# A change to a kernel

A Trainium2 kernel in Tile. Each change is traced through the code before it is run; then its result is given, and at the end why.

## The inputs

From the reference program:

~~~python
D_MODEL = 1024
BATCH = 1
SEQ = 1024
DEPTH = 2
GRID_W = 64
CTX_LEN = 256
HEAD_DIM = 64
ROPE_THETA = 10000.0
EPS = 1e-6
ATTN_SCALE = HEAD_DIM ** -0.5
Q_BLOCK = 128
ATT_WIDTH = D_MODEL // 2
ATT_HEADS = ATT_WIDTH // HEAD_DIM
ATT_KV_HEADS = ATT_HEADS // 4
ATT_GROUP = ATT_HEADS // ATT_KV_HEADS
ATT_KV_WIDTH = ATT_KV_HEADS * HEAD_DIM
POOL_WINDOWS = (2, 4, 8, 16)
POOL_WIDTH = D_MODEL // 4
POOL_GROUP_DIM = POOL_WIDTH // len(POOL_WINDOWS)
NA_WIDTH = D_MODEL // 4
NA_HEADS = NA_WIDTH // HEAD_DIM
NA_KH_MAX = 8
NA_KW = 16
MIX_WIDTH = ATT_WIDTH + POOL_WIDTH + NA_WIDTH
IN_SPLITS = (ATT_WIDTH, ATT_KV_WIDTH, ATT_KV_WIDTH, ATT_WIDTH,
             POOL_WIDTH, POOL_WIDTH,
             NA_WIDTH, NA_WIDTH, NA_WIDTH, NA_WIDTH)
IN_OFFSETS = tuple(int(o) for o in np.cumsum((0,) + IN_SPLITS))
IN_WIDTH = IN_OFFSETS[-1]
SPLIT_POINTS = IN_OFFSETS[1:-1]
kernel_name = "hybrid_parallel_heads_diffusion_block"
_drawn_inputs = setup_inputs
def setup_inputs(seed: int = 0) -> dict:
    key = jax.random.key(seed)
    ks = jax.random.split(key, 16)
    f32 = jnp.float32
    n = lambda k, shape: jax.random.normal(k, shape, f32)
    return {
        "x": n(ks[0], (BATCH, SEQ, D_MODEL)),
        "c": n(ks[1], (BATCH, D_MODEL)),
        "ctx": n(ks[2], (BATCH, CTX_LEN, D_MODEL)),
        "c_ctx": n(ks[3], (D_MODEL,)),
        "norm_gain": 1.0 + 0.02 * n(ks[4], (DEPTH, D_MODEL)),
        "w_mod": 0.5 * D_MODEL ** -0.5 * n(ks[5], (DEPTH, D_MODEL, 3 * D_MODEL)),
        "b_mod": 0.02 * n(ks[6], (DEPTH, 3 * D_MODEL)),
        "w_in": D_MODEL ** -0.5 * n(ks[7], (DEPTH, D_MODEL, IN_WIDTH)),
        "att_q_gain": 1.0 + 0.02 * n(ks[8], (DEPTH, HEAD_DIM)),
        "att_k_gain": 1.0 + 0.02 * n(ks[9], (DEPTH, HEAD_DIM)),
        "pool_w": POOL_GROUP_DIM ** -0.5 * n(ks[10], (DEPTH, len(POOL_WINDOWS), POOL_GROUP_DIM, POOL_GROUP_DIM)),
        "pool_scale": 1.0 + 0.02 * n(ks[11], (DEPTH, POOL_WIDTH)),
        "na_q_gain": 1.0 + 0.02 * n(ks[12], (DEPTH, HEAD_DIM)),
        "na_k_gain": 1.0 + 0.02 * n(ks[13], (DEPTH, HEAD_DIM)),
        "na_rpb": 0.1 * n(ks[14], (DEPTH, NA_HEADS, 2 * NA_KH_MAX - 1, 2 * NA_KW - 1)),
        "w_out": MIX_WIDTH ** -0.5 * n(ks[15], (DEPTH, MIX_WIDTH, D_MODEL)),
    }
def setup_inputs(seed=0):
    import zlib
    import numpy as np
    out = dict(_drawn_inputs(seed))
    spreads = {}
    factors = {'ctx': 5.203,
     'norm_gain': 8.0,
     'b_mod': 4.77,
     'att_q_gain': 8.0,
     'att_k_gain': 8.0,
     'pool_scale': 8.0,
     'na_q_gain': 8.0,
     'na_k_gain': 8.0,
     'na_rpb': 28.187}
    for name, (base, spread) in spreads.items():
        noise = np.random.default_rng([zlib.crc32(name.encode()), seed]).standard_normal(out[name].shape)
        drawn = base * np.exp(spread * noise) if base else spread * noise
        out[name] = __import__('jax').numpy.asarray(drawn.astype(out[name].dtype))
    for name, factor in factors.items():
        out[name] = (out[name] * factor).astype(out[name].dtype)
    return out
~~~

## The kernel

This version passes the check below. Parts that the changes do not touch are left out, as marked.

~~~python
from contextlib import ExitStack
import concourse.bass as bass
import concourse.tile as tile
from concourse import mybir
# ... lines 5 to 10 stand in the diff
PSUM = bass.MemoryType.PSUM
DRAM = bass.MemoryType.DRAM
P = 128
D = 1024
SEQ = 1024
CTX = 256
NT = SEQ + CTX
DEPTH = 2
KT = D // P
NTL = SEQ // P
NTT = NT // P
# ... lines 22 to 27 stand in the diff
RPB_H = 15 * 31
RPB_S = 2 * RPB_PAD + DEPTH * 4 * RPB_H
# ... lines 30 to 35 left out
class _Env:
    pass
# ... lines 38 to 58 left out
):
    nc = tc.nc
    PE, ACT, DVE, POOL, SP = nc.tensor, nc.scalar, nc.vector, nc.gpsimd, nc.sync
    def pool(name, bufs=1, space=None, side=None):
        kw = {}
        if space is not None:
            kw["space"] = space
        if space is not DRAM:
            kw["reuse_waits"] = "tile"
        if side is not None:
            kw["side"] = side
        return tc.tile_pool(name=name, bufs=bufs, **kw)
    ACT.preload_act_table_set("natural_log_exp_and_others")
    ctx.enter_context(tc.manual_schedule(engines={mybir.EngineType.PE}))
# ... lines 73 to 78 stand in the diff
    rpbd = dt_([64, RPB_S], "rpbd")
    xs = dt_([NTT, P, D], "xs")
    q1a = dt_([8, P, NT], "q1a", F32R)
# ... lines 82 to 86 left out
    agd = dt_([4, P, SEQ], "agd")
# ... lines 88 to 90 left out
    ident = const.tile([P, P], F32, name="ident")
    SP.dma_start(out=ident, in_=k_ident)
    ones = const.tile([P, 64], F32, name="ones")
# ... lines 94 to 97 left out
    SP.dma_start(out=cmask, in_=k_mask)
    hh = const.tile([P, KT, NT], F32R, name="hh")
    hl = const.tile([P, KT, NT], F32R, name="hl")
    cvec = const.tile([P, KT, 2], F32, name="cvec")
# ... lines 102 to 110 left out
        DVE.tensor_tensor(out=a, in0=y, in1=y, op=ALU.mult)
        DVE.scalar_tensor_tensor(out=a, in0=a, scalar=-0.5, in1=v, op0=ALU.mult, op1=ALU.mult)
        DVE.scalar_tensor_tensor(out=y, in0=a, scalar=1.5, in1=y, op0=ALU.add, op1=ALU.mult)
        return y
    def sigmoid(dst, src):
        ACT.activation(out=dst, in_=src, func=AF.Exp, scale=-1.0)
        ACT.activation(out=dst, in_=dst, func=AF.Ln, bias=onec)
        ACT.activation(out=dst, in_=dst, func=AF.Exp, scale=-1.0)
    craw = const.tile([P, KT, 2], F32, name="craw")
    SP.dma_start(out=craw[:, :, 0], in_=c[0].rearrange("(k p) -> p k", p=P))
# ... lines 121 to 153 stand in the diff
        SP.dma_start(out=g, in_=norm_gain[l].rearrange("(k p) -> p k", p=P))
        for v in range(2):
            SP.dma_start(out=bcol[:, l, v, :], in_=modd[l][v, 0:D].rearrange("(k p) -> p k", p=P))
            s = small.tile([P, KT], F32, tag="scol", name="scol")
# ... lines 158 to 183 stand in the diff
            dst = hh[:, k, t0 * P:t0 * P + w]
            ACT.activation(out=dst, in_=ps[:, :w], func=AF.Identity, scale=a, bias=b)
            tmp = hp.tile([P, 512], F32, name="htmp", bufs=2)
            POOL.tensor_scalar(out=tmp[:, :w], in0=dst.bitcast(F32), scalar1=1.0, scalar2=nb, op0=ALU.mult, op1=ALU.add)
            DVE.scalar_tensor_tensor(out=hl[:, k, t0 * P:t0 * P + w], in0=ps[:, :w], scalar=a, in1=tmp[:, :w],
                                     op0=ALU.mult, op1=ALU.subtract)
        return [lambda k=k: step(k) for k in range(KT)]
# ... lines 191 to 225 stand in the diff
            SP.dma_start(out=k2a[g, 0:64, :].bitcast(F32), in_=z1)
        SP.dma_start(out=rpbd[:, 0:RPB_PAD], in_=z[:, 0:RPB_PAD])
        SP.dma_start(out=rpbd[:, RPB_S - RPB_PAD:], in_=z[:, 0:RPB_PAD])
        SP.dma_start(out=rpbd[:, RPB_PAD:RPB_S - RPB_PAD],
                     in_=na_rpb.rearrange("l h a b -> (l h a b)").unsqueeze(0).to_broadcast([64, DEPTH * 4 * RPB_H]))
    for l in range(DEPTH):
        last = l == DEPTH - 1
        ntq = NTL if last else NTT
        chunks = ((0, 512), (512, 512)) if last else ((0, 512), (512, 512), (1024, 256))
# ... lines 235 to 263 stand in the diff
                a, b = hh[:, k, ts_], hl[:, k, ts_]
                PE.matmul(ps[:, :n], a, wh[:, off:off + n], start=(k == 0), stop=False)
                PE.matmul(ps[:, :n], a, wl[:, off:off + n], start=False, stop=False)
# ... lines 267 to 273 stand in the diff
                PE.matmul(ps[:, :n], wh[:, fs], hh[:, k, ts_], start=(k == 0), stop=False)
                PE.matmul(ps[:, :n], wh[:, fs], hl[:, k, ts_], start=False, stop=False)
                PE.matmul(ps[:, :n], wl[:, fs], hh[:, k, ts_], start=False, stop=(k == KT - 1))
            return ps
        def silu_to(dst, ps, n):
            s = wp.tile([P, 512], F32, name="sig", bufs=2)
            sigmoid(s[:, :n], ps)
# ... lines 281 to 287 stand in the diff
        L = ntok + (24 if last else 32)
        DVE.memset(zt[:, :, 0:8], 0.0)
        DVE.memset(zt[:, :, 8 + SEQ:24 + SEQ], 0.0)
        if not last:
            DVE.memset(zt[:, :, 24 + NT:32 + NT], 0.0)
        streams = [(0, 8, SEQ)] + ([] if last else [(SEQ, 24 + SEQ, CTX)])
        def pool_mix(f):
# ... lines 295 to 302 stand in the diff
                n = L - 2 * wid + 1
                POOL.tensor_tensor(out=nxt[:, :n], in0=cur[:, :n], in1=cur[:, wid:wid + n], op=ALU.add)
# ... lines 305 to 314 left out
        def pool_out(f, pl):
# ... lines 316 to 318 left out
                SP.dma_start(out=wbd[i * 64:(i + 1) * 64, i * 64:(i + 1) * 64], in_=pool_w[l, 2 * f + i])
# ... lines 320 to 348 stand in the diff
        pbx.close()
        W = load_w([(C_AK, 256), (C_NV, 256)])
# ... lines 351 to 357 stand in the diff
                g = ip.tile([P, 64], F32, name="g" + nm)
                SP.dma_start(out=g, in_=gain[l].unsqueeze(0).to_broadcast([P, 64]))
# ... lines 360 to 362 left out
                st = ip.tile([P, NTL, 64], F32, name="st" + nm)
# ... lines 364 to 382 left out
        def qk_norm(ps, nh, t, rope):
# ... lines 384 to 387 left out
            ss = small.tile([P, 8], F32, tag="qss", name="qss")
# ... lines 389 to 392 left out
            xn = ip.tile([P, 512], F32, name="qkn", bufs=3)
# ... lines 394 to 407 left out
            for a in range(2):
                for hf in range(2):
                    POOL.tensor_tensor(out=rv[:, :, a, hf, :], in0=xv[:, :, a, 1 - hf, :],
                                       in1=sv[:, a, hf, :].unsqueeze(1).to_broadcast([P, nh, 16]), op=ALU.mult)
# ... lines 412 to 418 stand in the diff
            lo = env.ip.tile([P, 4, P], F32R, name="qklo", bufs=3)
            ts_ = slice(t * P, (t + 1) * P)
# ... lines 421 to 439 left out
        for t in range(NTT):
            ps = proj_tok(W, t, 512)
            ACT.activation(out=av[:, t, :], in_=ps[:, 128:256], func=AF.Copy)
# ... lines 443 to 448 stand in the diff
        for t in range(ntq):
# ... lines 450 to 455 stand in the diff
        for t in range(NTT):
            if t < ntq:
                ps = proj_tok(W, t, 512)
# ... lines 459 to 464 stand in the diff
                lag.later(1, lambda xr=xr, t=t: qk_store(xr, 2, t, "k", env.gc["nk"], k1n, k2n))
            lag.tick()
        W = load_w([(C_AG, 512)])
# ... lines 468 to 479 left out
        gates += [lambda f=f, t0=t0, n=n: gate_feat(f, t0, n) for f in range(4) for t0, n in chunks[:2]]
        for g in gates[:2]:
# ... lines 482 to 492 stand in the diff
            T = ak_.tile([P, 14, 64], F32, name="ntab", bufs=2)
            I = ak_.tile([P, 10, 64], F32, name="itab", bufs=2)
# ... lines 495 to 499 left out
            ACT.activation(out=I, in_=T[:, 2:12], func=AF.Copy)
            POOL.memset(I[0:64, 8:10], NEG)
            POOL.memset(I[64:128, 0:1], NEG)
# ... lines 503 to 509 stand in the diff
            heads = (2 * pr, 2 * pr + 1)
# ... lines 511 to 517 left out
        for g in gates[2:]:
# ... lines 519 to 536 stand in the diff
            nl = nk * P
            base = 768 - nl
            nt = nk + 2
# ... lines 540 to 542 left out
            def scores(hi):
                if hi == 0:
                    st.gate = ap_.tile([P, P], F32, name="ngate", bufs=3)
                    SP.dma_start(out=st.gate, in_=gsrc)
# ... lines 547 to 553 stand in the diff
                    kc -= kbase
                    PE.matmul(S[:, o:o + n], q1, k1[:, kc:kc + n], start=True, stop=False)
                    PE.matmul(S[:, o:o + n], q2, k2[:, kc:kc + n], start=False, stop=True)
                m = small.tile([P, 1], F32, tag="m2", name="m2")
                DVE.reduce_max(out=m, in_=S[:, 768:1024], axis=AX.X)
                if nk:
                    m1 = small.tile([P, 1], F32, tag="m1", name="m1")
                    DVE.tensor_tensor_reduce(out=S[:, base:768], in0=S[:, base:768], in1=tabs[hi], scale=1.0, scalar=m,
                                             op0=ALU.add, op1=ALU.max, accum_out=m1)
# ... lines 563 to 569 stand in the diff
                DVE.reciprocal(out=r, in_=sm)
                DVE.tensor_scalar(out=st.rg[:, hi * 64:(hi + 1) * 64], in0=st.gate[:, hi * 64:(hi + 1) * 64], scalar1=r,
                                  scalar2=None, op0=ALU.mult)
# ... lines 573 to 602 stand in the diff
        for pr in range(2):
            for t in range(ntq):
                units.append(("n", pr, t))
# ... lines 606 to 611 left out
        def make_unit(kind, pr, t):
            if kind == "n":
# ... lines 614 to 617 left out
                cc = t // 4
                if cc not in cur["q"]:
                    cur["q"][cc] = [load_nq(2 * pr + hi, cc * 512, 512 if cc < 2 else 256) for hi in range(2)]
                qt = cur["q"][cc]
# ... lines 622 to 628 left out
                return pair_unit(t, 6 + pr, lambda hi: (qt[hi][:, ts_], qt[hi][:, ts_]), ks, 0,
                                 lambda hi, kt: nv[:, kt, (2 * pr + hi) * 64:(2 * pr + hi + 1) * 64], k0, nk, tb,
                                 ngd[t, :, pr * P:(pr + 1) * P])
            f, g = pr, pr // 2
            if cur.get("f") != f:
# ... lines 634 to 640 stand in the diff
                    SP.dma_start(out=t2[64:128, 1].bitcast(F32), in_=src[64:128, SEQ:NT].bitcast(F32))
                    cur["cq"].append(t2)
            cq = cur["cq"]
# ... lines 644 to 648 left out
        def gk(g):
# ... lines 650 to 657 stand in the diff
                fns[0](0)
            if p1:
                p1[1](0)
            if fns:
# ... lines 662 to 785 stand in the diff
                SP.dma_start(out=raw, in_=w_out[l, k * P:(k + 1) * P, :])
                oh = op.tile([P, D], F32R, name="woh", bufs=KT)
                ol = op.tile([P, D], F32R, name="wol", bufs=KT)
# ... lines 789 to 791 left out
            todo = []
            for t0, n in CHUNKS[:2] if last else CHUNKS:
                gb = op.tile([P, D], F32, name="gateb", bufs=1)
                SP.dma_start(out=gb, in_=modd[l][0 if t0 < NTL else 1, 2 * D:3 * D].unsqueeze(0).to_broadcast([P, D]))
                xts = []
                for i in range(n):
                    t = t0 + i
# ... lines 799 to 805 stand in the diff
                        for i2 in range(2):
                            cs = slice(i2 * 512, (i2 + 1) * 512)
                            PE.matmul(ps[:, i2, :], a, oh[:, cs], start=(k == 0), stop=False)
# ... lines 809 to 815 left out
                    elif t < NTL:
                        SP.dma_start(out=xs[t], in_=xt)
                    xts.append(xt)
                    for s in todo[:4]:
# ... lines 820 to 828 stand in the diff
    t = np.arange(SEQ)
# ... lines 830 to 839 left out
    c0 = np.clip(col - 8, 0, 48)
# ... lines 841 to 852 left out
def kernel(**inputs):
# ... lines 854 to 860 left out
    for name in _INS:
        a = _np.ascontiguousarray(inputs[name])
        arrays[f"in_{name}_dram"] = a
        args.append(nc.dram_tensor(f"in_{name}_dram", a.shape, _mybir.dt.from_np(a.dtype), kind="ExternalInput").ap())
    for name, a in _constants().items():
        arrays[f"in_{name}_dram"] = a
        args.append(nc.dram_tensor(f"in_{name}_dram", a.shape, _mybir.dt.from_np(a.dtype), kind="ExternalInput").ap())
    for i, (shape, dtype) in enumerate(_OUTS):
        dt = _mybir.dt.from_np(_np.dtype(dtype))
        args.append(nc.dram_tensor(f"out_{i}_dram", shape, dt, kind="ExternalOutput").ap())
# ... lines 871 to 875 left out
~~~

## The check

Each version is built for the chip and then run in the instruction-level simulator with its race detector on. The run must end, and the outputs must be finite and agree with the reference within bounds. A version can fail by a data race, a semaphore race, a deadlock, NaN or inf, wrong values, a read of memory that it has not written, or a refusal by the build. The simulator fills memory that was never written with NaN and refuses most reads of bytes that still belong to an earlier tile. Tile gives a tile its slot at its first write; tiles of one tag take their slots in the order in which the code first writes them, while other ready work may be reordered; a deadlock over slots is found when the kernel is built.

## Change 1, to the kernel above

~~~diff
--- before.py
+++ after.py
@@ -5,6 +5,7 @@
 from concourse._compat import with_exitstack
 F32 = mybir.dt.float32
 F32R = mybir.dt.float32r
+BF16 = mybir.dt.bfloat16
 AF = mybir.ActivationFunctionType
 ALU = mybir.AluOpType
 AX = mybir.AxisListType
@@ -22,6 +23,7 @@
 HD = 64
 EPS = 1e-6
 NEG = -1e30
+PB = 8
 C_AQ, C_AK, C_AG, C_BZ, C_NQ, C_NV, C_NG = 0, 512, 768, 1280, 1792, 2304, 2560
 POOL_W = (2, 4, 8, 16)
 RPB_PAD = 64
@@ -73,6 +75,15 @@
     dram = ctx.enter_context(pool("dram", 1, DRAM))
     const = ctx.enter_context(pool("const"))
     small = ctx.enter_context(pool("small", 4))
+    pss = ctx.enter_context(pool("pss", 2, PSUM))
+    pst = ctx.enter_context(pool("pst", 3, PSUM))
+    pso = ctx.enter_context(pool("pso", 1, PSUM))
+    def ps_pair(name):
+        return pss.tile([P, 1024], F32, tag="s2", name=name)
+    def ps_one(name):
+        return pst.tile([P, 512], F32, tag="t", name=name)
+    def ps_acc(name):
+        return pso.tile([P, 512], F32, tag="o", name=name)
     def dt_(shape, name, dt=F32):
         return dram.tile(shape, dt, name=name)
     modd = [dt_([2, 3 * D], f"modd{l}") for l in range(DEPTH)]
@@ -121,33 +132,26 @@
     SP.dma_start(out=craw[:, :, 1], in_=c_ctx.rearrange("(k p) -> p k", p=P))
     sigmoid(cvec, craw)
     DVE.tensor_tensor(out=cvec, in0=cvec, in1=craw, op=ALU.mult)
-    def mod_part(l, c0, nch, wpool, pspool, wbufs):
+    def mod_part(l, c0, wpool, wbufs):
         st = _Env()
-        w = nch * 512
-        def begin():
-            st.b = wpool.tile([1, w], F32, name="bmod")
-            SP.dma_start(out=st.b, in_=b_mod[l, c0:c0 + w].unsqueeze(0))
-            st.ps = pspool.tile([P, 512], F32, tag="b1", name="ps_mod")
         def step(k):
             if k == 0:
-                begin()
-            t = wpool.tile([P, w], F32, name="wmod", tag="wmod", bufs=wbufs)
-            SP.dma_start(out=t, in_=w_mod[l, k * P:(k + 1) * P, c0:c0 + w])
-            for n in range(nch):
-                PE.matmul(st.ps[32 * n:32 * n + 2, :], cvec[:, k, :], t[:, n * 512:(n + 1) * 512],
-                          start=(k == 0), stop=False)
+                st.b = wpool.tile([P, 256], F32, name="bmod")
+                for n in range(4):
+                    SP.dma_start(out=st.b[32 * n:32 * n + 2],
+                                 in_=b_mod[l, c0 + n * 256:c0 + (n + 1) * 256].unsqueeze(0).to_broadcast([2, 256]))
+                st.ps = ps_acc("ps_mod")
+            t = wpool.tile([P, D], F32, name="wmod", bufs=wbufs)
+            SP.dma_start(out=t, in_=w_mod[l, k * P:(k + 1) * P, c0:c0 + D])
+            for n in range(4):
+                PE.matmul(st.ps[32 * n:32 * n + 2, 0:256], cvec[:, k, :], t[:, n * 256:(n + 1) * 256],
+                          start=(k == 0), stop=(k == KT - 1))
             if k == KT - 1:
-                for n in range(nch):
-                    PE.matmul(st.ps[32 * n:32 * n + 2, :], ones[0:1, 0:2], st.b[:, n * 512:(n + 1) * 512],
-                              start=False, stop=True)
-                m = wpool.tile([P, 512], F32, name="msb")
-                for n in range(nch):
+                m = wpool.tile([P, 256], F32, name="msb")
+                for n in range(4):
                     r = slice(32 * n, 32 * n + 2)
-                    if n % 2:
-                        ACT.activation(out=m[r], in_=st.ps[r], func=AF.Copy)
-                    else:
-                        DVE.tensor_copy(m[r], st.ps[r])
-                    SP.dma_start(out=modd[l][:, c0 + n * 512:c0 + (n + 1) * 512], in_=m[r])
+                    DVE.tensor_tensor(out=m[r], in0=st.ps[r, 0:256], in1=st.b[r], op=ALU.add)
+                    SP.dma_start(out=modd[l][:, c0 + n * 256:c0 + (n + 1) * 256], in_=m[r])
         return [lambda k=k: step(k) for k in range(KT)]
     def mod_cols(l):
         g = small.tile([P, KT], F32, tag="gcol", name="gcol")
@@ -158,26 +162,30 @@
             SP.dma_start(out=s, in_=modd[l][v, D:2 * D].rearrange("(k p) -> p k", p=P))
             DVE.scalar_tensor_tensor(out=acol[:, l, v, :], in0=s, scalar=1.0, in1=g, op0=ALU.add, op1=ALU.mult)
             DVE.tensor_scalar(out=nbcol[:, l, v, :], in0=bcol[:, l, v, :], scalar1=-1.0, scalar2=None, op0=ALU.mult)
-    def h_norm(xts, hp):
+    def h_norm(xts, hp, keep):
         n = len(xts)
         ss = small.tile([P, 4], F32, tag="lnss", name="lnss")
-        xns = []
+        outs = []
         for i, xt in enumerate(xts):
-            xn = hp.tile([P, D], F32, name="xn", bufs=4)
-            ACT.activation(out=xn, in_=xt, func=AF.Square, accum_out=ss[:, i:i + 1])
-            xns.append(xn)
+            if keep:
+                o = hp.tile([P, D], F32, name="xn", bufs=4)
+                outs.append(o)
+            else:
+                o = hp.tile([P, D], BF16, name="sqx")
+                outs.append(xt)
+            ACT.activation(out=o, in_=xt, func=AF.Square, accum_out=ss[:, i:i + 1])
         vv = small.tile([P, 4], F32, tag="lnv", name="lnv")
         DVE.tensor_scalar(out=vv[:, :n], in0=ss[:, :n], scalar1=1.0 / D, scalar2=EPS, op0=ALU.mult, op1=ALU.add)
         y = rsqrt(vv[:, :n], n, "ln")
         for i, xt in enumerate(xts):
-            DVE.tensor_scalar(out=xns[i], in0=xt, scalar1=y[:, i:i + 1], scalar2=None, op0=ALU.mult)
-        return xns
-    def h_steps(l, t0, xns, hp, pspool):
+            DVE.tensor_scalar(out=outs[i], in0=xt, scalar1=y[:, i:i + 1], scalar2=None, op0=ALU.mult)
+        return outs
+    def h_steps(l, t0, xns, hp):
         n = len(xns)
         v = 0 if t0 < NTL else 1
         w = n * P
         def step(k):
-            ps = pspool.tile([P, 512], F32, tag="tp", name="ps_ht")
+            ps = ps_one("ps_ht")
             for i in range(n):
                 PE.transpose(ps[:, i * P:(i + 1) * P], xns[i][:, k * P:(k + 1) * P], ident)
             a, b, nb = acol[:, l, v, k:k + 1], bcol[:, l, v, k:k + 1], nbcol[:, l, v, k:k + 1]
@@ -191,35 +199,31 @@
     def x_rows(t):
         return x[0, t * P:(t + 1) * P, :] if t < NTL else ctx_in[0, (t - NTL) * P:(t - NTL + 1) * P, :]
     CHUNKS = ((0, 4), (4, 4), (8, 2))
-    pro = ExitStack()
-    pm = pro.enter_context(pool("pm"))
-    pmps = pro.enter_context(pool("pmps", 2, PSUM))
-    xns0 = []
-    for t0, n in CHUNKS:
-        xts = []
-        for i in range(n):
-            xt = pm.tile([P, D], F32, name="xt", bufs=4)
-            SP.dma_start(out=xt, in_=x_rows(t0 + i))
-            xts.append(xt)
-        if t0 == 0:
-            xns0.append(h_norm(xts, pm))
-            for s in mod_part(0, 0, 4, pm, pmps, 4):
+    wst = ExitStack()
+    wp = wst.enter_context(pool("wp0", side="right"))
+    pmx = ExitStack()
+    pm = pmx.enter_context(pool("pm", side="right"))
+    todo = []
+    with pool("pmw") as pmw:
+        for c0 in (0, D):
+            for s in mod_part(0, c0, pmw, 6):
                 s()
-            mod_cols(0)
-            h0 = h_steps(0, t0, xns0[0], pm, pmps)
-        else:
-            h0 = h_steps(0, t0, h_norm(xts, pm), pm, pmps)
-        for s in h0:
-            s()
-    for s in mod_part(0, 2 * D, 2, pm, pmps, 4):
-        s()
-    pro.close()
-    with pool("kz") as kz:
-        z = kz.tile([64, NT], F32, name="kzero")
+        mod_cols(0)
+        for t0, n in CHUNKS:
+            xts = []
+            for i in range(n):
+                xt = pm.tile([P, D], F32, name="xt", bufs=6)
+                SP.dma_start(out=xt, in_=x_rows(t0 + i))
+                xts.append(xt)
+            todo += h_steps(0, t0, h_norm(xts, pm, False), pm)
+        for _ in range(KT):
+            todo.pop(0)()
+    def emit_constants(kz):
+        z = kz.tile([64, NT], F32, name="kzero", tag="sa")
         DVE.memset(z, 0.0)
         for h in range(4):
             SP.dma_start(out=k2n[h, 0:64, :].bitcast(F32), in_=z)
-        z1 = kz.tile([64, NT], F32, name="kone")
+        z1 = kz.tile([64, NT], F32, name="kone", tag="sb")
         DVE.memset(z1, 0.0)
         DVE.memset(z1[0:1, :], 1.0)
         for g in range(2):
@@ -235,29 +239,40 @@
         lag = _Lag()
         env = _Env()
         lay = ExitStack()
+        acc = _Env()
+        acc.n = 0
         lp = lay.enter_context(pool(f"lay{l}"))
         av = lp.tile([P, NTT, 128], F32, name="av")
         nv = lp.tile([P, NTT, 256], F32, name="nv")
-        wst = ExitStack()
-        wp = wst.enter_context(pool(f"wp{l}", side="right"))
-        ips = wst.enter_context(pool(f"ips{l}", 4, PSUM))
+        if l:
+            wst = ExitStack()
+            wp = wst.enter_context(pool(f"wp{l}", side="right"))
+        def acc_tile(name):
+            if acc.n % 2 == 0:
+                acc.t = ps_pair(name)
+            acc.n += 1
+            return acc.t[:, (acc.n - 1) % 2 * 512:((acc.n - 1) % 2 + 1) * 512]
+        def fill(n=1):
+            for _ in range(n):
+                if todo:
+                    todo.pop(0)()
         def load_w(cols):
             n = sum(b for _, b in cols)
             tiles = []
             for k in range(KT):
-                raw = wp.tile([P, 512], F32, name="wraw", bufs=3)
+                raw = wp.tile([P, 512], F32, name="wraw", bufs=2)
                 o = 0
                 for c0, w in cols:
                     SP.dma_start(out=raw[:, o:o + w], in_=w_in[l, k * P:(k + 1) * P, c0:c0 + w])
                     o += w
-                wh = wp.tile([P, 512], F32R, name="wh", bufs=12)
-                wl = wp.tile([P, 512], F32R, name="wl", bufs=12)
+                wh = wp.tile([P, 512], F32R, name="wh", bufs=10)
+                wl = wp.tile([P, 512], F32R, name="wl", bufs=10)
                 ACT.activation(out=wh[:, :n], in_=raw[:, :n], func=AF.Copy)
                 DVE.tensor_tensor(out=wl[:, :n], in0=raw[:, :n], in1=wh[:, :n].bitcast(F32), op=ALU.subtract)
                 tiles.append((wh, wl))
             return tiles
         def proj_tok(W, t, n, off=0):
-            ps = ips.tile([P, 512], F32, tag="acc", name="ps_tok")
+            ps = acc_tile("ps_tok")
             ts_ = slice(t * P, (t + 1) * P)
             for k in range(KT):
                 wh, wl = W[k]
@@ -267,7 +282,7 @@
                 PE.matmul(ps[:, :n], b, wh[:, off:off + n], start=False, stop=(k == KT - 1))
             return ps
         def proj_feat(W, f, t0, n):
-            ps = ips.tile([P, 512], F32, tag="acc", name="ps_feat")
+            ps = acc_tile("ps_feat")
             fs, ts_ = slice(f * P, (f + 1) * P), slice(t0, t0 + n)
             for k in range(KT):
                 wh, wl = W[k]
@@ -281,7 +296,7 @@
             DVE.tensor_tensor(out=dst, in0=ps, in1=s[:, :n], op=ALU.mult)
         pbx = ExitStack()
         pb = pbx.enter_context(pool(f"pb{l}"))
-        pbs = pbx.enter_context(pool(f"pbs{l}", 2, PSUM))
+        env.pb = pb
         zt = pb.tile([P, 2, NT + 32], F32, name="zt")
         ub = pb.tile([P, 2, NT], F32, name="ub")
         ntok = SEQ if last else NT
@@ -295,8 +310,8 @@
             icnt = pb.tile([P, NT], F32, name="icnt", bufs=1)
             SP.dma_start(out=icnt[:, :ntok], in_=k_icnt[f, :, :ntok])
             z = zt[:, f]
-            sa = pb.tile([P, NT + 32], F32, name="sa")
-            sb = pb.tile([P, NT + 32], F32, name="sb")
+            sa = pb.tile([P, NT + 32], F32, name="sa", tag="sa")
+            sb = pb.tile([P, NT + 32], F32, name="sb", tag="sb")
             pl = pb.tile([P, NT], F32, name="pl")
             cur, nxt, wid = z, sa, 1
             for g in range(2 * f + 2):
@@ -320,29 +335,40 @@
             psc = pb.tile([P, 1], F32, name="psc", bufs=2)
             SP.dma_start(out=psc, in_=pool_scale[l, f * P:(f + 1) * P].unsqueeze(1))
             for t0, n in chunks:
-                ps = pbs.tile([P, 512], F32, tag="b1", name="ps_pb")
+                ps = ps_one("ps_pb")
                 PE.matmul(ps[:, :n], wbd, pl[:, t0:t0 + n], start=True, stop=True)
                 DVE.scalar_tensor_tensor(out=ub[:, f, t0:t0 + n], in0=ps[:, :n], scalar=psc, in1=ub[:, f, t0:t0 + n],
                                          op0=ALU.mult, op1=ALU.mult)
                 SP.dma_start(out=upd[f, :, t0:t0 + n], in_=ub[:, f, t0:t0 + n])
         W = load_w([(C_BZ, 512)])
-        for f in range(2):
-            for t0, n in chunks:
-                o = t0 + (8 if t0 < SEQ else 24)
+        for t0, n in chunks:
+            for f in range(4):
                 ps = proj_feat(W, f, t0, n)
-                ACT.activation(out=zt[:, f, o:o + n], in_=ps[:, :n], func=AF.Copy)
+                if f < 2:
+                    o = t0 + (8 if t0 < SEQ else 24)
+                    ACT.activation(out=zt[:, f, o:o + n], in_=ps[:, :n], func=AF.Copy)
+                else:
+                    silu_to(ub[:, f - 2, t0:t0 + n], ps[:, :n], n)
+                fill(3)
+        if l == 0:
+            pmx.close()
+            modp = wst.enter_context(pool("modp", side="right"))
+            todo += mod_part(0, 2 * D, modp, 2)
+            for c0 in (0, D, 2 * D):
+                todo += mod_part(1, c0, modp, 2)
+            todo.append(lambda: mod_cols(1))
+        pb = pbx.enter_context(pool(f"pc{l}"))
+        if l == 0:
+            emit_constants(pb)
         pl = pool_mix(0)
-        for f in range(2):
-            for t0, n in chunks:
-                ps = proj_feat(W, 2 + f, t0, n)
-                silu_to(ub[:, f, t0:t0 + n], ps[:, :n], n)
         W = load_w([(C_NG, 256)])
         for t in range(ntq):
             ps = proj_tok(W, t, 256)
             g = wp.tile([P, 512], F32, name="gate", bufs=2)
             silu_to(g[:, :256], ps[:, :256], 256)
             SP.dma_start(out=ngd[t], in_=g[:, :256])
-            if t == 1:
+            fill()
+            if t == 3:
                 pool_out(0, pl)
                 pl = pool_mix(1)
         pool_out(1, pl)
@@ -351,7 +377,6 @@
         ipx = ExitStack()
         def open_ip():
             env.ip = ipx.enter_context(pool(f"ip{l}"))
-            env.ipt = ipx.enter_context(pool(f"ipt{l}", 2, PSUM))
             ip = env.ip
             env.tabs = {}
             for nm, gain, sc in (("k", att_k_gain, 1.0), ("q", att_q_gain, 0.125)):
@@ -412,7 +437,7 @@
             POOL.tensor_tensor(out=r[:, :w], in0=r[:, :w], in1=r2[:, :w], op=ALU.add)
             return r
         def qk_store(xr, np_, t, kind, gain, dst1, dst2=None):
-            ps = env.ipt.tile([P, 4, P], F32, tag="tp", name="ps_qk")
+            ps = ps_one("ps_qk").rearrange("p (a b) -> p a b", a=4)
             for i in range(np_):
                 PE.transpose(ps[:, i, :], xr[:, i * P:(i + 1) * P], ident)
             hi = env.ip.tile([P, 4, P], F32R, name="qkhi", bufs=3)
@@ -443,6 +468,7 @@
             ACT.activation(out=nv[:, t, :], in_=ps[:, 256:512], func=AF.Copy)
             lat = t < NTL
             xr = qk_norm(ps[:, 0:128], 2, t, "k" if lat else None)
+            fill()
             lag.later(1, lambda xr=xr, t=t, lat=lat: qk_store(xr, 1, t, "k", None if lat else env.gc["ak"], k1a, k2a))
             lag.tick()
         W = load_w([(C_AQ, 512)])
@@ -450,6 +476,7 @@
             ps = proj_tok(W, t, 512)
             lat = t < NTL
             xr = qk_norm(ps, 8, t, "q" if lat else None)
+            fill()
             lag.later(2, lambda xr=xr, t=t, lat=lat: qk_store(xr, 4, t, "q", None if lat else env.gc["aq"], q1a))
             lag.tick()
         W = load_w([(C_NQ, 512)])
@@ -459,6 +486,7 @@
                 xr = qk_norm(ps, 8, t, None)
                 lag.later(1, lambda xr=xr, t=t: qk_store(xr, 2, t, "q", env.gc["nq"], q1n))
                 lag.later(1, lambda xr=xr, t=t: qk_store(xr[:, 256:512], 2, t, "k", env.gc["nk"], k1n, k2n))
+                fill()
             else:
                 ps = proj_tok(W, t, 256, 256)
                 xr = qk_norm(ps[:, 0:256], 4, t, None)
@@ -482,11 +510,12 @@
             g()
             lag.tick()
         lag.flush()
+        fill(len(todo))
         ipx.close()
         attx = ExitStack()
         ak_ = attx.enter_context(pool(f"attk{l}"))
         def load_k(src):
-            t = ak_.tile([P, NT], F32R, name="kst", bufs=4)
+            t = ak_.tile([P, NT], F32R, name="kst", bufs=6)
             SP.dma_start(out=t.bitcast(F32), in_=src.bitcast(F32))
             return t
         def na_table(h):
@@ -503,7 +532,7 @@
             POOL.memset(I[64:128, 9:10], NEG)
             return T.rearrange("p a k -> p (a k)"), I.rearrange("p a k -> p (a k)")
         def load_nq(h, c0, n):
-            t = ak_.tile([P, 512], F32R, name="nq", bufs=6)
+            t = ak_.tile([P, 512], F32R, name="nq", tag="q", bufs=8)
             SP.dma_start(out=t[:, :n].bitcast(F32), in_=q1n[h, :, c0:c0 + n].bitcast(F32))
             return t
         def na_load(pr):
@@ -519,18 +548,13 @@
             g()
         wst.close()
         ap_ = attx.enter_context(pool(f"attp{l}", side="right"))
-        pro_ = ExitStack()
-        sps = pro_.enter_context(pool(f"nas{l}", 2, PSUM))
-        tps = pro_.enter_context(pool(f"nat{l}", 2, PSUM))
-        ops1 = pro_.enter_context(pool(f"nao{l}", 1, PSUM))
-        ops2 = pro_.enter_context(pool(f"nag{l}", 1, PSUM))
         def store_u(f, t0, n, u):
             dst = hh[:, f, t0:t0 + n]
             ACT.activation(out=dst, in_=u, func=AF.Copy)
             DVE.tensor_tensor(out=hl[:, f, t0:t0 + n], in0=u, in1=dst.bitcast(F32), op=ALU.subtract)
         for f in range(2):
             for t0, n in chunks:
-                u = ap_.tile([P, 512], F32, name="fin", bufs=6)
+                u = ap_.tile([P, 512], F32, name="fin", tag="fin", bufs=5)
                 SP.dma_start(out=u[:, :n], in_=upd[f, :, t0:t0 + n])
                 store_u(4 + f, t0, n, u[:, :n])
         def pair_unit(t, f, qs, ks, kbase, vs, k0, nk, tabs, gsrc):
@@ -547,7 +571,7 @@
                     st.rg = ap_.tile([P, P], F32, name="rg", bufs=3)
                 q1, q2 = qs(hi)
                 k1, k2 = ks[hi]
-                S = sps.tile([P, 1024], F32, tag="s2", name="ps_s")
+                S = ps_pair("ps_s")
                 segs = [(base, k0 * P, 512 - base), (512, k0 * P + 512 - base, 256)] if nk else []
                 segs.append((768, SEQ, 256))
                 for o, kc, n in segs:
@@ -563,7 +587,7 @@
                     m = m1
                 nm = small.tile([P, 1], F32, tag="nm", name="nm")
                 DVE.tensor_scalar(out=nm, in0=m, scalar1=-1.0, scalar2=None, op0=ALU.mult)
-                p = ap_.tile([P, 1024], F32, name="prob", bufs=7)
+                p = ap_.tile([P, 1024], F32, name="prob", tag="prob", bufs=PB)
                 sm = small.tile([P, 1], F32, tag="sm", name="sm")
                 ACT.activation(out=p[:, base:1024], in_=S[:, base:1024], func=AF.Exp, bias=nm, accum_out=sm)
                 r = small.tile([P, 1], F32, tag="rr", name="rr")
@@ -573,30 +597,27 @@
                 st.p[hi] = p
             def transposes(hi):
                 p = st.p[hi]
-                pt = ap_.tile([P, 1024], F32, name="probt", tag="prob", bufs=7)
-                for i0 in range(0, nt, 4):
-                    n = min(4, nt - i0)
-                    T = tps.tile([P, 512], F32, tag="t", name="ps_t")
-                    for i in range(n):
-                        o = base + (i0 + i) * P
-                        PE.transpose(T[:, i * P:(i + 1) * P], p[:, o:o + P], ident)
-                    if hi == 0 or i0:
-                        ACT.activation(out=pt[:, i0 * P:(i0 + n) * P], in_=T[:, :n * P], func=AF.Copy)
+                blocks = [p[:, base + i * P:base + (i + 1) * P] for i in range(nt)] + ([st.rg] if hi else [])
+                pt = ap_.tile([P, 1024], F32, name="probt", tag="prob", bufs=PB)
+                for i0 in range(0, len(blocks), 4):
+                    part = blocks[i0:i0 + 4]
+                    T = ps_one("ps_t")
+                    for i, b in enumerate(part):
+                        PE.transpose(T[:, i * P:(i + 1) * P], b, ident)
+                    o = pt[:, i0 * P:(i0 + len(part)) * P]
+                    if hi == 0 and i0 == 0:
+                        DVE.tensor_copy(o, T[:, :len(part) * P])
                     else:
-                        DVE.tensor_copy(pt[:, i0 * P:(i0 + n) * P], T[:, :n * P])
+                        ACT.activation(out=o, in_=T[:, :len(part) * P], func=AF.Copy)
                 st.pt[hi] = pt
             def values():
-                o_ps = ops1.tile([P, P], F32, tag="o", name="ps_o")
+                o_ps = ps_acc("ps_o")
                 for i, kt in enumerate(tiles):
                     for hi in range(2):
-                        PE.matmul(o_ps[hi * 64:(hi + 1) * 64, :], vs(hi, kt), st.pt[hi][:, i * P:(i + 1) * P],
+                        PE.matmul(o_ps[hi * 64:(hi + 1) * 64, 0:P], vs(hi, kt), st.pt[hi][:, i * P:(i + 1) * P],
                                   start=(i == 0), stop=(i == nt - 1))
-                g_ps = ops2.tile([P, P], F32, tag="g", name="ps_g")
-                PE.transpose(g_ps, st.rg, ident)
-                rgt = ap_.tile([P, P], F32, name="rgt", bufs=2)
-                ACT.activation(out=rgt, in_=g_ps, func=AF.Copy)
                 u = ap_.tile([P, P], F32, name="una", bufs=2)
-                DVE.tensor_tensor(out=u, in0=o_ps, in1=rgt, op=ALU.mult)
+                DVE.tensor_tensor(out=u, in0=o_ps[:, 0:P], in1=st.pt[1][:, nt * P:(nt + 1) * P], op=ALU.mult)
                 store_u(f, t * P, P, u)
             return scores, transposes, values
         units = []
@@ -634,7 +655,7 @@
                 cur["f"] = f
                 cur["cq"] = []
                 for hi in range(2):
-                    t2 = ap_.tile([P, 2, CTX], F32R, name="gq", bufs=8)
+                    t2 = ak_.tile([P, 2, CTX], F32R, name="cq", tag="q", bufs=8)
                     src = q1a[2 * f + hi]
                     SP.dma_start(out=t2[:, 0].bitcast(F32), in_=src[:, SEQ:NT].bitcast(F32))
                     DVE.memset(t2[0:64, 1].bitcast(F32), 0.0)
@@ -650,8 +671,88 @@
             if g not in gks:
                 gks[g] = (load_k(k1a[g]), load_k(k2a[g]))
             return gks[g]
+        def ga_unit(cc, g, pr):
+            f = 2 * g + pr
+            cs = slice(cc * 512, (cc + 1) * 512)
+            st = _Env()
+            st.q1, st.q2, st.mx = [None] * 2, [None] * 2, [None] * 2
+            st.p, st.acc = {}, [None] * 2
+            k1, k2 = gk(g)
+            def shift(i):
+                hi, j = divmod(i, 10)
+                if j == 0:
+                    src = q1a[2 * f + hi]
+                    for lst in (st.q1, st.q2):
+                        lst[hi] = ak_.tile([P, 512], F32R, name="gq", tag="q", bufs=8)
+                        SP.dma_start(out=lst[hi].bitcast(F32), in_=src[:, cs].bitcast(F32))
+                    st.mx[hi] = small.tile([P, 4, 3], F32, tag="gmx", name="gmx")
+                q1, mx = st.q1[hi], st.mx[hi]
+                S = ps_one("ps_m")
+                if j < 8:
+                    qt, half = divmod(j, 2)
+                    PE.matmul(S, q1[:, qt * P:(qt + 1) * P], k1[:, half * 512:(half + 1) * 512], start=True, stop=True)
+                    DVE.reduce_max(out=mx[:, qt, half:half + 1], in_=S, axis=AX.X)
+                    return
+                q0 = 2 * (j - 8)
+                for i in range(2):
+                    PE.matmul(S[:, i * 256:(i + 1) * 256], q1[:, (q0 + i) * P:(q0 + i + 1) * P], k1[:, SEQ:NT], start=True, stop=True)
+                DVE.reduce_max(out=mx[:, q0:q0 + 2, 2], in_=S.rearrange("p (a b) -> p a b", a=2), axis=AX.X)
+                if j < 9:
+                    return
+                nn = small.tile([P, 4], F32R, tag="gnn", name="gnn")
+                DVE.tensor_reduce(out=nn, in_=mx, op=ALU.max, axis=AX.X, negate=True)
+                for i in range(4):
+                    SP.dma_start(out=st.q2[hi][0:1, i * P:(i + 1) * P].bitcast(F32), in_=nn[:, i:i + 1].bitcast(F32))
+            def scores(hi, kp):
+                S = ps_pair("ps_st").rearrange("p (a b) -> p a b", a=2)
+                for i in range(2):
+                    kc = slice((2 * kp + i) * P, (2 * kp + i + 1) * P)
+                    PE.matmul(S[:, i, :], k1[:, kc], st.q1[hi], start=True, stop=False)
+                    PE.matmul(S[:, i, :], k2[:, kc], st.q2[hi], start=False, stop=True)
+                p = ap_.tile([P, 2, 512], F32, name="gp", tag="prob", bufs=PB)
+                ACT.activation(out=p, in_=S, func=AF.Exp)
+                st.p[hi, kp] = p
+                pf = p.rearrange("p a b -> p (a b)")
+                if kp == 1:
+                    st.acc[hi] = ap_.tile([P, 1024], F32, name="gacc", tag="prob", bufs=PB)
+                    POOL.tensor_tensor(out=st.acc[hi], in0=st.p[hi, 0].rearrange("p a b -> p (a b)"), in1=pf, op=ALU.add)
+                elif kp > 1:
+                    eng = DVE if kp == 4 else POOL
+                    eng.tensor_tensor(out=st.acc[hi], in0=st.acc[hi], in1=pf, op=ALU.add)
+                if kp == 4:
+                    DVE.tensor_tensor(out=st.acc[hi][:, 0:512], in0=st.acc[hi][:, 0:512], in1=st.acc[hi][:, 512:1024], op=ALU.add)
+            def values(kp, i):
+                if kp == 0 and i == 0:
+                    st.o = ps_acc("ps_go")
+                kt = 2 * kp + i
+                for hi in range(2):
+                    PE.matmul(st.o[hi * 64:(hi + 1) * 64, :], av[:, kt, g * 64:(g + 1) * 64], st.p[hi, kp][:, i, :],
+                              start=(kt == 0), stop=(kt == NTT - 1))
+                if kt == NTT - 1:
+                    st.osb = ap_.tile([P, 512], F32, name="gosb", tag="fin", bufs=5)
+                    ACT.activation(out=st.osb, in_=st.o, func=AF.Copy)
+            def finish():
+                s_ps = ps_one("ps_gs")
+                for hi in range(2):
+                    PE.matmul(s_ps[hi * 64:(hi + 1) * 64, :], ones, st.acc[hi][:, 0:512], start=True, stop=True)
+                gt = ap_.tile([P, 512], F32, name="ggate", tag="fin", bufs=5)
+                SP.dma_start(out=gt, in_=agd[f, :, cs])
+                r0 = ap_.tile([P, 512], F32, name="gr0", tag="fin", bufs=5)
+                ACT.activation(out=r0, in_=s_ps, func=AF.Ln)
+                ACT.activation(out=r0, in_=r0, func=AF.Exp, scale=-1.0)
+                t1 = ap_.tile([P, 512], F32, name="gt1", tag="fin", bufs=5)
+                DVE.tensor_tensor(out=t1, in0=s_ps, in1=r0, op=ALU.mult)
+                DVE.scalar_tensor_tensor(out=t1, in0=t1, scalar=-2.0, in1=r0, op0=ALU.add, op1=ALU.mult)
+                POOL.tensor_tensor(out=gt, in0=gt, in1=st.osb, op=ALU.mult)
+                DVE.scalar_tensor_tensor(out=t1, in0=t1, scalar=-1.0, in1=gt, op0=ALU.mult, op1=ALU.mult)
+                store_u(f, cc * 512, 512, t1)
+            return shift, scores, values, finish
+        gunits = [ga_unit(cc, g, pr) for cc in range(2) for g in range(2) for pr in range(2)]
+        NS = 20
+        shifts = [lambda i=i: gunits[0][0](i) for i in range(NS)]
         prev = [None, None]
-        for u in units + [None, None]:
+        nun = len(units)
+        for n, u in enumerate(units + [None, None]):
             fns = make_unit(*u) if u else None
             p1, p2 = prev
             if fns:
@@ -662,124 +763,44 @@
                 fns[0](1)
             if p1:
                 p1[1](1)
+            if n >= nun - 8:
+                for _ in range(2):
+                    shifts.pop(0)()
             if p2:
                 p2[2]()
             prev = [fns, p1]
-        pro_.close()
-        gax = ExitStack()
-        sps = gax.enter_context(pool(f"gas{l}", 2, PSUM))
-        mps = gax.enter_context(pool(f"gam{l}", 1, PSUM))
-        ops1 = gax.enter_context(pool(f"gao{l}", 1, PSUM))
-        ops2 = gax.enter_context(pool(f"gag{l}", 1, PSUM))
-        def ga_unit(cc, g, pr):
-            f = 2 * g + pr
-            cs = slice(cc * 512, (cc + 1) * 512)
-            st = _Env()
-            st.q1, st.q2, st.mx = [None] * 2, [None] * 2, [None] * 2
-            st.p, st.acc = {}, [None] * 2
-            k1, k2 = gk(g)
-            def shift(hi, j):
-                if j == 0:
-                    src = q1a[2 * f + hi]
-                    for lst in (st.q1, st.q2):
-                        lst[hi] = ap_.tile([P, 512], F32R, name="gq", bufs=8)
-                        SP.dma_start(out=lst[hi].bitcast(F32), in_=src[:, cs].bitcast(F32))
-                    st.mx[hi] = small.tile([P, 8], F32, tag="gmx", name="gmx")
-                q1, mx = st.q1[hi], st.mx[hi]
-                S = mps.tile([P, 1024], F32, tag="m", name="ps_m")
-                if j < 4:
-                    for i in range(2):
-                        PE.matmul(S[:, i * 512:(i + 1) * 512], q1[:, j * P:(j + 1) * P], k1[:, i * 512:(i + 1) * 512],
-                                  start=True, stop=True)
-                    DVE.reduce_max(out=mx[:, j:j + 1], in_=S, axis=AX.X)
-                    return
-                for i in range(4):
-                    PE.matmul(S[:, i * 256:(i + 1) * 256], q1[:, i * P:(i + 1) * P], k1[:, SEQ:NT], start=True, stop=True)
-                DVE.reduce_max(out=mx[:, 4:8], in_=S.rearrange("p (a b) -> p a b", a=4), axis=AX.X)
-                m = small.tile([P, 4], F32, tag="gm", name="gm")
-                DVE.tensor_tensor(out=m, in0=mx[:, 0:4], in1=mx[:, 4:8], op=ALU.max)
-                nn = small.tile([P, 4], F32R, tag="gnn", name="gnn")
-                DVE.tensor_scalar(out=nn, in0=m, scalar1=-1.0, scalar2=None, op0=ALU.mult)
-                for i in range(4):
-                    SP.dma_start(out=st.q2[hi][0:1, i * P:(i + 1) * P].bitcast(F32), in_=nn[:, i:i + 1].bitcast(F32))
-            def scores(hi, kp):
-                S = sps.tile([P, 2, 512], F32, tag="s2", name="ps_st")
-                for i in range(2):
-                    kc = slice((2 * kp + i) * P, (2 * kp + i + 1) * P)
-                    PE.matmul(S[:, i, :], k1[:, kc], st.q1[hi], start=True, stop=False)
-                    PE.matmul(S[:, i, :], k2[:, kc], st.q2[hi], start=False, stop=True)
-                p = ap_.tile([P, 2, 512], F32, name="gp", tag="prob", bufs=7)
-                ACT.activation(out=p, in_=S, func=AF.Exp)
-                st.p[hi, kp] = p
-                pf = p.rearrange("p a b -> p (a b)")
-                if kp == 1:
-                    st.acc[hi] = ap_.tile([P, 1024], F32, name="gacc", tag="prob", bufs=7)
-                    POOL.tensor_tensor(out=st.acc[hi], in0=st.p[hi, 0].rearrange("p a b -> p (a b)"), in1=pf, op=ALU.add)
-                elif kp > 1:
-                    eng = DVE if kp == 4 else POOL
-                    eng.tensor_tensor(out=st.acc[hi], in0=st.acc[hi], in1=pf, op=ALU.add)
-                if kp == 4:
-                    DVE.tensor_tensor(out=st.acc[hi][:, 0:512], in0=st.acc[hi][:, 0:512], in1=st.acc[hi][:, 512:1024], op=ALU.add)
-            def values(kp):
-                if kp == 0:
-                    st.o = ops1.tile([P, 512], F32, tag="o", name="ps_go")
-                for i in range(2):
-                    kt = 2 * kp + i
-                    for hi in range(2):
-                        PE.matmul(st.o[hi * 64:(hi + 1) * 64, :], av[:, kt, g * 64:(g + 1) * 64], st.p[hi, kp][:, i, :],
-                                  start=(kt == 0), stop=(kt == NTT - 1))
-                if kp == 4:
-                    st.osb = ap_.tile([P, 512], F32, name="gosb", tag="fin", bufs=6)
-                    ACT.activation(out=st.osb, in_=st.o, func=AF.Copy)
-            def finish():
-                s_ps = ops2.tile([P, 512], F32, tag="s", name="ps_gs")
-                for hi in range(2):
-                    PE.matmul(s_ps[hi * 64:(hi + 1) * 64, :], ones, st.acc[hi][:, 0:512], start=True, stop=True)
-                gt = ap_.tile([P, 512], F32, name="ggate", tag="fin", bufs=6)
-                SP.dma_start(out=gt, in_=agd[f, :, cs])
-                r0 = ap_.tile([P, 512], F32, name="gr0", tag="fin", bufs=6)
-                ACT.activation(out=r0, in_=s_ps, func=AF.Ln)
-                ACT.activation(out=r0, in_=r0, func=AF.Exp, scale=-1.0)
-                t1 = ap_.tile([P, 512], F32, name="gt1", tag="fin", bufs=6)
-                DVE.tensor_tensor(out=t1, in0=s_ps, in1=r0, op=ALU.mult)
-                DVE.scalar_tensor_tensor(out=t1, in0=t1, scalar=-2.0, in1=r0, op0=ALU.add, op1=ALU.mult)
-                POOL.tensor_tensor(out=gt, in0=gt, in1=st.osb, op=ALU.mult)
-                DVE.scalar_tensor_tensor(out=t1, in0=t1, scalar=-1.0, in1=gt, op0=ALU.mult, op1=ALU.mult)
-                store_u(f, cc * 512, 512, t1)
-            return shift, scores, values, finish
-        gunits = [ga_unit(cc, g, pr) for cc in range(2) for g in range(2) for pr in range(2)]
-        for hi in range(2):
-            for j in range(5):
-                gunits[0][0](hi, j)
+        while shifts:
+            shifts.pop(0)()
         nu = len(gunits)
         for i in range(nu):
             shift, scores, values, finish = gunits[i]
             pv = gunits[i - 1] if i else None
             nx = gunits[i + 1] if i + 1 < nu else None
             for kp in range(5):
+                m = [lambda a=4 * kp + b: nx[0](a) for b in range(4)] if nx else [lambda: None] * 4
+                lagv = None
+                if kp:
+                    lagv = lambda h, kp=kp: values(kp - 1, h)
+                elif pv:
+                    lagv = lambda h: pv[2](4, h)
                 scores(0, kp)
-                if nx:
-                    nx[0](2 * kp // 5, 2 * kp % 5)
-                if kp:
-                    values(kp - 1)
-                elif pv:
-                    pv[2](4)
+                m[0]()
+                if lagv:
+                    lagv(0)
+                m[1]()
                 scores(1, kp)
-                if nx:
-                    nx[0]((2 * kp + 1) // 5, (2 * kp + 1) % 5)
+                m[2]()
+                if lagv:
+                    lagv(1)
+                m[3]()
                 if kp == 2 and pv:
                     pv[3]()
-        gunits[-1][2](4)
+        gunits[-1][2](4, 0)
+        gunits[-1][2](4, 1)
         gunits[-1][3]()
-        gax.close()
         attx.close()
         lay.close()
-        if not last:
-            with pool(f"pm{l}") as wp2, pool(f"pmps{l}", 2, PSUM) as pp:
-                for s in mod_part(l + 1, 0, 4, wp2, pp, 4) + mod_part(l + 1, 2 * D, 2, wp2, pp, 4):
-                    s()
-                mod_cols(l + 1)
-        with pool(f"op{l}") as op, pool(f"ops{l}", 2, PSUM) as ops, pool(f"opt{l}", 2, PSUM) as opt:
+        with pool(f"op{l}") as op:
             wo = []
             for k in range(KT):
                 raw = op.tile([P, D], F32, name="woraw", bufs=2)
@@ -799,7 +820,7 @@
                     ts_ = slice(t * P, (t + 1) * P)
                     xt = op.tile([P, D], F32, name="xr", bufs=5)
                     SP.dma_start(out=xt, in_=x_rows(t) if l == 0 else xs[t])
-                    ps = ops.tile([P, 2, 512], F32, tag="y", name="ps_y")
+                    ps = ps_pair("ps_y").rearrange("p (a b) -> p a b", a=2)
                     for k in range(KT):
                         oh, ol = wo[k]
                         a, b = hh[:, k, ts_], hl[:, k, ts_]
@@ -820,9 +841,10 @@
                         s()
                     todo = todo[4:]
                 if not last:
-                    todo += h_steps(l + 1, t0, h_norm(xts, op), op, opt)
+                    todo += h_steps(l + 1, t0, h_norm(xts, op, True), op)
             for s in todo:
                 s()
+            todo = []
 def _constants():
     import numpy as np
     ident = np.eye(P, dtype=np.float32)
~~~

### Trace

1. The hunks, in order.
- Header: `BF16`, `PB = 8`.
- Shared PSUM pools `pss` (2 × [P,1024]), `pst` (3 × [P,512]) and `pso` (1 × [P,512]).
- `mod_part`: 1024 columns as 4 × 256 in four quadrants of `ps_acc`, bias by a DVE add.
- `h_norm(keep)`: BF16 `sqx`, in-place scaling of `xt`. `h_steps` uses `ps_one`.
- Prologue: `wp0` and `pm` on the right, `pmw` on the left, `todo`. `emit_constants` uses tags "sa" and "sb".
- Layer: `acc_tile` halves, `fill`, `wraw` 3→2, `wh`/`wl` 12→10, `modp` inside `wst`, pool `pc{l}`.
- `qk_store` on `ps_one`. `kst` 4→6; `nq`, `cq` and `gq` share tag "q" with 8 slots in `ak_`; `fin` 5; `prob` 8.
- `transposes`/`values`: `st.rg` becomes an extra transposed block.
- `ga_unit` moved before the unit loop, with 20 shift steps per unit and split values.
- Output projection on `ps_pair`; `todo = []`.

2. PSUM total. `pss` takes 2 × 4096 B = 4 banks, `pst` 3, `pso` 1. That is 8 of 8, and no other PSUM pool remains in the printed lines. It closes.

3. `mod_part`. Does one group's start clear another's bits? Outputs are `st.ps[32 * n:32 * n + 2, 0:256]`, one quadrant each. The Trainium skill's page PSUM — Partial Sum Buffer says that a start clears the bank over only the quadrants written, so n = 0..3 are independent. The bias DMA writes exactly rows 32n, 32n+1, the rows `st.b[r]` reads. The add has one PSUM input and one SBUF input. Good.

4. `xt` has 6 slots for 10 tiles. xt6 and xt7 (chunk 1) wait for xt0 and xt1, last read by chunk 0's transposes. Those depend only on chunk 0's norm and on `mod_cols(0)`, and precede chunk 1's transposes on PE. After them four slots are free, which serves xt6 to xt9. No cycle.

5. `todo` before `pmx.close()`. There are 24 steps and 8 are popped at once, leaving 16. The first token chunk runs f = 0..3 with `fill(3)`, 12 steps, so the 8 of tokens 512..1023 are done before the second chunk reads `hh`. The rest drain by its second f. When `pm` closes nothing of it is pending.

6. Constants. z (tag "sa") and z1 (tag "sb") are written by memset and read by DMA, then `pool_mix` takes those slots. The later `sa` tile waits for the DMA reads. It closes.

7. `acc_tile`: two halves of one pair are two different banks, since 512 fp32 fill a bank. Each projection starts in its own bank. Closed.

8. `transposes`: hi = 1 has nt + 1 blocks, at most 8, so `pt` of 1024 columns holds them. `values` reads `st.pt[1][:, nt * P:(nt + 1) * P]`, which was written. One PSUM input remains in the multiply.

9. `gmx` [P,4,3]: j = 0..7 writes columns 0 and 1 for qt 0..3; j = 8 and 9 write column 2 for rows 0..1 and 2..3. All 12 entries are written before `tensor_reduce`. The F32R result is stored as a max, not a sum.

10. SBUF, by phase, bytes per partition. Always present: `hh` and `hl`, 8 × 1280 × 4 = 40960 each, 81920; `ident` 512; `ones` 256. Together 82688, without the small tiles. `lay`: `av` 5120 + `nv` 10240 = 15360. `wp`: 2 + 10 + 10 + 2 (`sig`) + 2 (`gate`) = 26 × 2048 = 53248. `modp`: 2 × 4096 + 1024 + 1024 = 10240.
- With `pm` (24576 + 2048 + 4096 = 30720) and `pb` (10496 + 10240 = 20736): 82688 + 15360 + 53248 + 30720 + 20736 = 202752.
- With `pb` and `pc` (icnt 5120, sa 5248, sb 5248, pl 5120 = 20736, without `wbd` and `psc`): 82688 + 15360 + 63488 + 41472 = 203008.
Both fit about 208 KiB, the usable size in the Trainium skill's page SBUF — State Buffer.

11. Does `ak_` fit while `wst` is still open? The order is `ipx.close()`, `ak_ = attx.enter_context(pool(f"attk{l}"))`, `for g in gates[2:]:`, `wst.close()`. So `ak_` is opened beside `wp0` and `modp`. `ak_`: `kst` 6 × 5120 = 30720, tag "q" 8 × 2048 = 16384, `ntab` 2 × 3584 = 7168, `itab` 2 × 2560 = 5120, sum 59392. Layer 0 total: 82688 + 15360 + 59392 + 53248 + 10240 = 220928, which is about 8,100 above the usable size.

12. The same moment in the passing code: `wp` was 31 × 2048 = 63488 and `ak_` 20480 + 12288 + 12288 = 45056, total 206592. That fits. The change keeps `wp` + `modp` at exactly 63488 but grows `ak_` by 14336. In layer 1 without `modp` the total is 210688 before the small tiles, within about 2,200 of the limit; the small tiles' sizes are partly left out.

13. Would a pool that takes space only as its tags are first used escape this? Tag "q" is first written in the unit loop, after `wst.close()`; without it the sum is 204544. But `wp0` is opened below `pm` on the right and its tags are first used by `load_w` after `pm` is open, so a stack placement has to know its size at the opening. The split of `pc` from `pb`, opened only after `pmx.close()`, fits that reading. The builder's rule is not printed, so this is strong but not certain.

14. After `wst.close()`: `ap_` is 32768 + 10240 + 1536 + 1536 + 1024 = 47104, total 82688 + 15360 + 59392 + 47104 = 204544. That phase fits.

15. Slots of `kst`. `gunits = [...]` now stands before the unit loop, and each `ga_unit` calls `gk(g)` at once, so four tiles for g = 0, 1 are loaded ahead of the loop and live into the last units. If `na_load(1)` is called inside `make_unit`, its four tiles (two heads, two operands each) find only 2 of 6 slots free, while the group units that would free the rest come later on PE: a deadlock at build. The lines calling `na_load` are left out, so this stays possible. Loaded before `gunits`, the order has no cycle.

16. Weighing. Arithmetic and data flow close in steps 3 to 9. Two faults remain, both met at build: the overlap of `attk0` with `wp0` and `modp`, about 8,100 B over on printed sizes, and a possible `kst` cycle. The space check comes first where pools are placed whole. The forecast is a refusal for lack of SBUF, with the deadlock next.

Verdict before the run: the build refuses it (chance of passing: 24 in 100).

### Result

The version was refused by the build.

~~~text
ValueError: Not enough space for pool "attk0" with 58 kb per partition, max_allocated=0 in MemoryType.SB. There was 46.8125 kb per partition left
  Pool allocated at kernel.py:516
  line 894, in kernel: hybrid_block_kernel(tc, *args)
~~~

## Trying a fix

Step 11 found it: "attk0" asks 59392 B, the message's 58 kb, and only 46.8125 kb remain beside `wp0` and `modp`. Without `modp`, 58176 B still falls short in layer 1, so `wst` must close first. Step 15's possible `kst` cycle is mended by loading keys late.

~~~diff
--- before.py
+++ after.py
@@ -513,4 +513,7 @@
         fill(len(todo))
         ipx.close()
+        for g in gates[2:]:
+            g()
+        wst.close()
         attx = ExitStack()
         ak_ = attx.enter_context(pool(f"attk{l}"))
@@ -545,7 +548,4 @@
         na0 = na_load(0)
         nq0 = [load_nq(h, 0, 512) for h in range(2)]
-        for g in gates[2:]:
-            g()
-        wst.close()
         ap_ = attx.enter_context(pool(f"attp{l}", side="right"))
         def store_u(f, t0, n, u):
@@ -678,6 +678,6 @@
             st.q1, st.q2, st.mx = [None] * 2, [None] * 2, [None] * 2
             st.p, st.acc = {}, [None] * 2
-            k1, k2 = gk(g)
             def shift(i):
+                k1, k2 = gk(g)
                 hi, j = divmod(i, 10)
                 if j == 0:
@@ -705,4 +705,5 @@
                     SP.dma_start(out=st.q2[hi][0:1, i * P:(i + 1) * P].bitcast(F32), in_=nn[:, i:i + 1].bitcast(F32))
             def scores(hi, kp):
+                k1, k2 = gk(g)
                 S = ps_pair("ps_st").rearrange("p (a b) -> p a b", a=2)
                 for i in range(2):
~~~

With `wst` closed first, `attk` and `attp` add to 204544 B plus about 3520 B of small tiles, within about 208 KiB in both layers. The remaining gates need `wp`, not `attk`, and keep their place on PE. Group keys now enter `kst` after the second neighbourhood pair, so six slots suffice. The risk left is a hidden slot cycle or race elsewhere; passing is more likely than not. Chance of passing: 72 in 100.

The patched version passed the check.

The run confirms that the patched version builds and passes; no chip ran it. The patch cures the fault: `attk` no longer stands open beside the pools of `wst`. "`wst` must close first" is too strong: with `modp` closed, one slot fewer in tag "q" needs 57344 B of 58176. That counts space only. The `gk` hunks rest on left-out `na_load` calls and were not tested alone. "About 3520 B" assumes a limit of exactly 212992.

## Why change 1 failed

The rule comes from the message: a pool must fit whole beside the pools still open, whichever tags have been written by then. So it does not help that the `fill()` calls have already used the last tile of `modp`; only closing its stack gives the bytes back. Before the change, `attk` was 14336 B smaller, with four `kst` slots and six of `nq`, and the old `wp` was as large as `wp` and `modp` together, so the sum fit while `wst` stood open.

On a chip. The build refuses this version, so no program exists and nothing reaches a chip.

The trace in hindsight. Step 11 decided it, and step 12's comparison holds. Step 11's excess counts the printed tiles only; the message gives 11456 B, and the difference of about 3,400 B is in tiles left out of the sum. On that reading step 12's layer 1, about 2,100 B below the limit, would be about 1,200 B over as well.

The result settles the doubt of step 13: the pool is charged whole, not tag by tag. Step 13 is wrong that tag "q" is first written after `wst.close()`: the patch's context shows `nq0 = [load_nq(h, 0, 512) for h in range(2)]` ahead of that close, and `load_nq` writes a tile of tag "q". It does not settle step 15, which rested on the left-out calls of `na_load`; a `kst` cycle was not run. The patched version moves `gk(g)` out of the body of `ga_unit`, so the early load named there is gone from it.

To carry over. When a change enlarges a pool or adds one to a stack, add up in bytes every pool still open at the line where the next pool opens, each at its full tag sizes, and check which close comes only after that line.
